# A change to a kernel

A Trainium2 kernel in Tile. Each change is traced through the code before it is run; then its result is given, and at the end why.

## The inputs

From the reference program:

~~~python
D_MODEL = 2048
BATCH = 1
SEQ = 256
DEPTH = 1
GRID_W = 64
CTX_LEN = 256
DA_HEADS = 8
DA_DH = 64
DA_DV = 2 * DA_DH
GLA_HEADS = 4
GLA_DK = 128
GLA_DV = 256
GLA_RANK = 16
GLA_TAU = 16.0
GLA_CHUNK = 64
PEER_HEADS = 8
PEER_NKEYS = 128
PEER_NEXP = PEER_NKEYS * PEER_NKEYS
PEER_DQ = 256
PEER_TOPK = 16
PEER_TOK_BLOCK = 128
Q_BLOCK = 128
ROPE_BASE = 10000.0
EPS = 1e-6
DA_QK_W = DA_HEADS * 2 * DA_DH
DA_V_W = DA_HEADS * DA_DV
GLA_QK_W = GLA_HEADS * GLA_DK
GLA_V_W = GLA_HEADS * GLA_DV
IN_WIDTHS = (DA_QK_W, DA_QK_W, DA_V_W, GLA_QK_W, GLA_QK_W, GLA_V_W, GLA_V_W, 2 * GLA_RANK, D_MODEL, D_MODEL)
IN_W = sum(IN_WIDTHS)
kernel_name = 'hybrid_diffattn_gla_peer_dit_block'
_drawn_inputs = setup_inputs
def setup_inputs(seed: int = 0) -> dict:
    key = jax.random.key(seed)
    ks = list(jax.random.split(key, 32))
    nrm = lambda shape, s: jax.random.normal(ks.pop(), shape, jnp.float32) * s
    D = D_MODEL
    return {
        'x': nrm((BATCH, SEQ, D), 1.0),
        'c': nrm((BATCH, D), 1.0),
        'ctx': nrm((BATCH, CTX_LEN, D), 1.0),
        'c_ctx': nrm((D,), 1.0),
        'ada_w': nrm((DEPTH, D, 6 * D), 0.5 * D ** -0.5),
        'ada_b': nrm((DEPTH, 6 * D), 0.01),
        'norm1_g': 1.0 + nrm((DEPTH, D), 0.02),
        'norm2_g': 1.0 + nrm((DEPTH, D), 0.02),
        'w_in': nrm((DEPTH, D, IN_W), D ** -0.5),
        'da_qn_g': 1.0 + nrm((DEPTH, DA_DH), 0.02),
        'da_kn_g': 1.0 + nrm((DEPTH, DA_DH), 0.02),
        'da_lam_q1': nrm((DEPTH, DA_DH), 0.1),
        'da_lam_k1': nrm((DEPTH, DA_DH), 0.1),
        'da_lam_q2': nrm((DEPTH, DA_DH), 0.1),
        'da_lam_k2': nrm((DEPTH, DA_DH), 0.1),
        'da_subln_g': 1.0 + nrm((DEPTH, DA_DV), 0.02),
        'gla_w2_f': nrm((DEPTH, GLA_RANK, GLA_QK_W), GLA_RANK ** -0.5),
        'gla_b_f': nrm((DEPTH, GLA_QK_W), 0.1),
        'gla_w2_b': nrm((DEPTH, GLA_RANK, GLA_QK_W), GLA_RANK ** -0.5),
        'gla_b_b': nrm((DEPTH, GLA_QK_W), 0.1),
        'gla_norm_g': 1.0 + nrm((DEPTH, GLA_DV), 0.02),
        'w_br_a': nrm((DEPTH, DA_V_W, D), DA_V_W ** -0.5),
        'w_br_b': nrm((DEPTH, GLA_V_W, D), GLA_V_W ** -0.5),
        'w_out': nrm((DEPTH, D, D), D ** -0.5),
        'peer_wq': nrm((DEPTH, D, PEER_HEADS * PEER_DQ), D ** -0.5),
        'peer_keys': nrm((DEPTH, PEER_HEADS, 2, PEER_NKEYS, PEER_DQ // 2), (PEER_DQ // 2) ** -0.5),
        'peer_u': nrm((DEPTH, PEER_NEXP, D), D ** -0.5),
        'peer_v': nrm((DEPTH, PEER_NEXP, D), 1.0),
    }
def setup_inputs(seed=0):
    import zlib
    import numpy as np
    out = dict(_drawn_inputs(seed))
    spreads = {}
    factors = {'norm1_g': 4.56,
     'da_qn_g': 8.0,
     'da_kn_g': 8.0,
     'da_lam_q1': 8.0,
     'da_lam_k1': 7.496,
     'da_lam_q2': 200.0,
     'da_lam_k2': 4.628,
     'da_subln_g': 180.339,
     'gla_b_f': 5.594,
     'gla_b_b': 5.371,
     'gla_norm_g': 18.993,
     'norm2_g': 21.846}
    for name, (base, spread) in spreads.items():
        noise = np.random.default_rng([zlib.crc32(name.encode()), seed]).standard_normal(out[name].shape)
        drawn = base * np.exp(spread * noise) if base else spread * noise
        out[name] = __import__('jax').numpy.asarray(drawn.astype(out[name].dtype))
    for name, factor in factors.items():
        out[name] = (out[name] * factor).astype(out[name].dtype)
    return out
~~~

## The kernel

This version passes the check below. Parts that the changes do not touch are left out, as marked.

~~~python
from contextlib import ExitStack
import concourse.bass as bass
import concourse.tile as tile
from concourse import mybir
from concourse._compat import with_exitstack
F32 = mybir.dt.float32
F32R = mybir.dt.float32r
U32 = mybir.dt.uint32
AF = mybir.ActivationFunctionType
OP = mybir.AluOpType
AX = mybir.AxisListType
PSUM = bass.MemoryType.PSUM
DRAM = bass.MemoryType.DRAM
D = 2048
T = 256
KT = 16
# ... lines 17 to 26 left out
class Stream:
    def __init__(self, nc, pool, blocks, nraw, nsplit, look, on_pool=(), whole=()):
        self.nc, self.pool, self.blocks, self.on_pool, self.whole = nc, pool, blocks, on_pool, whole
# ... lines 30 to 33 left out
    def later(self, f):
        self.pend.append(f)
    def flush(self):
        while self.pend:
            self.pend.pop(0)()
    def load_to(self, n):
        while self.d < min(n, len(self.blocks)):
            r = self.pool.tile([128, 1024], F32, name="wraw", bufs=self.nraw)
            self.nc.sync.dma_start(r, self.blocks[self.d])
            self.raw[self.d] = r
            self.d += 1
    def next(self):
        nc = self.nc
        while self.s < min(self.i + self.look, len(self.blocks)):
            self.load_to(self.s + self.nraw)
            r = self.raw.pop(self.s)
            if self.s in self.whole:
                self.parts[self.s] = (r, None)
                self.s += 1
                continue
            hi = self.pool.tile([128, 1024], F32R, name="whi", bufs=self.nsplit)
            lo = self.pool.tile([128, 1024], F32R, name="wlo", bufs=self.nsplit)
            nc.scalar.activation(hi, r, AF.Copy)
            e = nc.gpsimd if self.s in self.on_pool else nc.vector
            e.tensor_tensor(lo, r, hi.bitcast(F32), OP.subtract)
            self.parts[self.s] = (hi, lo)
            self.s += 1
        self.load_to(self.s + self.nraw)
        p = self.parts.pop(self.i)
        self.i += 1
        self.flush()
        return p
class Jobs:
    def __init__(self):
        self.lanes = {}
    def add(self, lane, gen, wait=1):
        self.lanes.setdefault(lane, []).append([wait, gen])
    def tick(self, n=1):
        for lane in list(self.lanes.values()):
            if lane:
                j = lane[0]
                j[0] -= n
                if j[0] <= 0:
                    try:
                        j[0] = next(j[1]) or 1
                    except StopIteration:
                        lane.pop(0)
# ... lines 81 to 87 left out
def block_kernel(ctx, tc, a, out, dbg=None):
    nc = tc.nc
    ctx.enter_context(tc.manual_schedule())
    V, S, G, PE = nc.vector, nc.scalar, nc.gpsimd, nc.tensor
    cst = ctx.enter_context(tc.tile_pool(name="cst", bufs=1))
    wpool = ctx.enter_context(tc.tile_pool(name="wpool", bufs=1))
    dram = ctx.enter_context(tc.tile_pool(name="dram", bufs=1, space=DRAM))
    wa, br = (lambda i: [a["w_a"][2 * i], a["w_a"][2 * i + 1]]), (lambda i: [a["w_br"][i]])
    blocks, on_pool = [], set()
    for i in range(49 + NGA):
        if i == 0 or (i < 25 and i % 3 != 0) or (25 <= i < 49 and (i - 25) % 6 < 3):
            on_pool |= {len(blocks) + 1} if i < 25 and i % 3 == 1 else {len(blocks), len(blocks) + 1}
        blocks += wa(i)
    for m in range(16):
        if m + NGA < 16:
            blocks += wa(49 + m + NGA)
        on_pool |= {len(blocks), len(blocks) + 2}
# ... lines 105 to 111 stand in the diff
    ccols = cst.tile([128, 2, KT], F32)
    nc.sync.dma_start(ccols, a["ccols"])
    K0 = cst.tile([128, C_END0], F32)
    ident = K0[:, C_ID:C_ID + 128]
    eps = cst.tile([128, 1], F32)
    V.memset(eps, EPS)
    one = cst.tile([128, 1], F32)
    V.memset(one, 1.0)
    def rsqrt(pool, v, shape, name, ytag=None, ttag=None):
        y = pool.tile(shape, F32, name=name + "y", tag=ytag or name + "y", bufs=1)
        t = pool.tile(shape, F32, name=name + "t", tag=ttag or name + "t", bufs=1)
        S.activation(t, v, AF.Ln, bias=eps[:, 0:1])
        S.activation(y, t, AF.Exp, scale=-0.5)
        V.scalar_tensor_tensor(t, v, EPS, y, op0=OP.add, op1=OP.mult)
        V.scalar_tensor_tensor(t, t, -0.5, y, op0=OP.mult, op1=OP.mult)
        V.scalar_tensor_tensor(y, t, 1.5, y, op0=OP.add, op1=OP.mult)
        return y
    def explog():
        S.preload_act_table_set("natural_log_exp_and_others")
    def split(hi, lo, x):
        S.activation(hi, x, AF.Copy)
        V.tensor_tensor(lo, x, hi.bitcast(F32), OP.subtract)
    nlam = cst.tile([128, 1], F32)
# ... lines 135 to 140 stand in the diff
    pst = ExitStack()
    ps = pst.enter_context(tc.tile_pool(name="ps1", bufs=1, space=PSUM))
    def sp(name):
        return ps.tile([128, 512], F32, name="sp", bufs=5)
# ... lines 145 to 150 stand in the diff
        nc.sync.dma_start(K0, a["consts0"])
        gs1 = p0.tile([128, KT, 2], F32)
        ada1 = p0.tile([128, 32, 2], F32)
        o2048 = p0.tile([128, 128], F32)
        G.memset(o2048, 1.0 / 2048)
        xs = p0.tile([128, KT, 512], F32)
        sc = p0.tile([128, 2, KT], F32)
        cm = p0.tile([128, KT, 128], F32R)
        G.memset(cm.bitcast(F32), 0.0)
# ... lines 160 to 165 stand in the diff
        V.tensor_tensor(cm[:, :, 2:4].rearrange("p k c -> p c k"), sc,
                        cm[:, :, 0:2].bitcast(F32).rearrange("p k c -> p c k"), OP.subtract)
        ss = sp("ss")
        acols = sp("acols")[:, 0:64].rearrange("p (a b) -> p a b", b=2)
        rows, normed = {}, [0]
        tot = p0.tile([128, 512], F32)
        def cols_job(g):
            r = rows.pop(g)
            for j in range(4):
                PE.matmul(acols[:, 4 * g + j, :], r[0:4, j * 128:(j + 1) * 128],
                          K0[0:4, C_SEL:C_SEL + 2], start=True, stop=True)
            yield 1
            c = slice(4 * g, 4 * g + 4)
            V.tensor_tensor(ada1[:, c], acols[:, c],
                            P[:, P_ADAB:P_ADAB + 32][:, c, None].to_broadcast([128, 4, 2]), OP.add)
            if g >= 4:
                k0 = 4 * g - 16
                V.scalar_tensor_tensor(gs1[:, k0:k0 + 4], ada1[:, c], 1.0,
                                       P[:, P_N1 + k0:P_N1 + k0 + 4][:, :, None].to_broadcast([128, 4, 2]),
                                       op0=OP.add, op1=OP.mult)
                jobs.add("h", h_job(k0), 1)
        def h_job(k0):
            while normed[0] < k0 + 4:
                yield 1
            for n in range(6):
                if n < 4:
                    k = k0 + n
# ... lines 193 to 195 left out
                if 1 <= n < 5:
                    S.activation(H[:, 0, k0 + n - 1], xs[:, k0 + n - 1], AF.Copy)
                if n >= 2:
                    k = k0 + n - 2
                    V.tensor_tensor(H[:, 1, k], xs[:, k], H[:, 0, k].bitcast(F32), OP.subtract)
                yield 1
        def norm_job():
            for k in range(0, KT, 4):
                nc.sync.dma_start(xs[:, k:k + 4, 0:256], a["ctx_t"][:, k:k + 4])
                nc.sync.dma_start(xs[:, k:k + 4, 256:512], a["x_t"][:, k:k + 4])
                yield 1
            yield 2
            for k in range(KT):
                if k == 0:
                    S.activation(tot, xs[:, 0], AF.Square)
                else:
                    sq = p0.tile([128, 512], F32, name="sq", bufs=2)
                    S.activation(sq, xs[:, k], AF.Square)
                    G.tensor_tensor(tot, tot, sq, OP.add)
                yield 1
            PE.matmul(ss, o2048, tot, start=True, stop=True)
            yield 1
            rstd = rsqrt(p0, ss, [128, 512], "n1")
            yield 2
            for k in range(0, KT, 2):
                G.tensor_tensor(xs[:, k:k + 2], xs[:, k:k + 2],
                                rstd[:, None, :].to_broadcast([128, 2, 512]), OP.mult)
                normed[0] = k + 2
                yield 1
        def lam_job():
            lamv = p0.tile([128, 4, 64], F32, name="lamv", tag="sq", bufs=2)
            nc.sync.dma_start(lamv, a["lam"][None].to_broadcast([128, 4, 64]))
            yield 4
            lsum = p0.tile([128, 2], F32)
            for i in range(2):
                V.scalar_tensor_tensor(lamv[:, 2 * i], lamv[:, 2 * i], 1.0, lamv[:, 2 * i + 1],
                                       op0=OP.mult, op1=OP.mult, accum_out=lsum[:, i:i + 1])
            S.activation(lsum, lsum, AF.Exp)
            V.tensor_tensor(nlam, lsum[:, 1:2], lsum[:, 0:1], OP.subtract)
# ... lines 235 to 238 left out
        for g in (0, 4, 1, 5, 2, 6, 3, 7):
            acc = ps.tile([128, 512], F32, name="acc", bufs=3)
            for q in range(8):
                hi, lo = A.next()
                for j in range(2):
                    k = q * 2 + j
                    c = slice(j * 512, (j + 1) * 512)
                    if lo is None:
                        PE.matmul(acc[0:4], cf[:, k], hi[:, c], start=False, stop=(k == KT - 1))
                    else:
                        PE.matmul(acc, cm[:, k], hi[:, c], start=(k == 0), stop=False)
                        PE.matmul(acc, cm[:, k], lo[:, c], start=False, stop=(k == KT - 1))
                jobs.tick()
            rows[g] = p0.tile([4, 512], F32, name="rows", bufs=1)
            S.activation(rows[g], acc[0:4], AF.Copy)
            jobs.add("cols", cols_job(g), 1)
        W.load_to(3)
        jobs.drain()
    if dbg:
        dbg("H", H.bitcast(F32).rearrange("p a k t -> p (a k t)"))
        if dbg.upto == 0:
            pst.close()
            mid.close()
            return
    yst = ExitStack()
    ypool = yst.enter_context(tc.tile_pool(name="ypool", bufs=1))
    o256 = ypool.tile([128, 128], F32)
    V.memset(o256, 1.0 / 256)
    YA = ypool.tile([128, 2, 8, 256], F32R)
    glr = ypool.tile([32, 512], F32)
    in2 = ExitStack()
    handoff = yst.enter_context(tc.tile_pool(name="handoff", bufs=1))
    ade = []
# ... lines 272 to 281 stand in the diff
                ade.append((cb, i, q, r))
                if len(ade) > 2:
                    ada2_sum(*ade.pop(0))
                yield wait[i % len(wait)]
            while ade:
                ada2_sum(*ade.pop(0))
                yield 1
        c = slice(i0, i1)
        V.tensor_tensor(gcols[:, c], gpart[:, c, 0], gpart[:, c, 1], OP.add)
        V.tensor_tensor(gcols[:, c], gcols[:, c], P[:, P_ADAB + 32:P_ADAB + 96][:, c], OP.add)
    def ada2_sum(cb, i, q, r):
        V.scalar_tensor_tensor(r, r, 1.0, cb, op0=OP.mult, op1=OP.mult, accum_out=gpart[:, i, q:q + 1])
    def product(c0, n, out_, rhs=None, nk=KT):
        acc = ps.tile([128, 512], F32, name="acc", bufs=3)
        for k in range(nk):
            if k % 8 == 0:
                hi, lo = W.next()
            h = hi[:, (k % 8) * 128:(k % 8) * 128 + 128]
            l = lo[:, (k % 8) * 128:(k % 8) * 128 + 128]
            src = H if rhs is None else rhs
            mh, ml = src[:, 0, k, c0:c0 + n], src[:, 1, k, c0:c0 + n]
            PE.matmul(acc[:, :n], h, mh, start=(k == 0), stop=False)
            PE.matmul(acc[:, :n], h, ml, start=False, stop=False)
            PE.matmul(acc[:, :n], l, mh, start=False, stop=(k == nk - 1))
            if (k + 1) % (1024 // n) == 0:
                jobs.tick()
        W.later(lambda: out_(acc))
    def da_values(pool, vt, vh, vl):
        p = sp("vt")
        for b in range(4):
            PE.transpose(p[:, b * 128:(b + 1) * 128], vt[:, b * 128:(b + 1) * 128], ident)
        yield 1
        S.activation(vh, p, AF.Copy)
        yield 1
        V.tensor_tensor(vl, p, vh.bitcast(F32), OP.subtract)
        yield
    def newton(t, v, y):
        V.scalar_tensor_tensor(t, v, EPS, y, op0=OP.add, op1=OP.mult)
        V.scalar_tensor_tensor(t, t, -0.5, y, op0=OP.mult, op1=OP.mult)
        V.scalar_tensor_tensor(y, t, 1.5, y, op0=OP.add, op1=OP.mult)
    def da_head(pool, j, tq, sq, sk, vh, vl):
        psk = sp("ssk")
        PE.matmul(psk, K[:, C_B64:C_B64 + 128], sk, start=True, stop=True)
        psq = sp("ssq")[:, 0:4]
        for b in range(2):
            PE.matmul(psq[:, 2 * b:2 * b + 2], sq[:, b * 128:(b + 1) * 128], K[:, C_BLK2:C_BLK2 + 2],
# ... lines 328 to 333 left out
        for v, y, t in ((psk, rk, tk_), (psq, rq, tq_)):
            S.activation(t, v, AF.Ln, bias=eps[:, 0:1])
# ... lines 336 to 341 left out
        V.tensor_scalar(rq, rq, 0.125, None, op0=OP.mult)
# ... lines 343 to 345 left out
        V.tensor_tensor(sw, sw, K[:, C_SIN:C_SIN + 256][:, None, :].to_broadcast([128, 2, 256]), OP.mult)
        yield 1
        V.tensor_tensor(xq, xq, K[:, C_COS:C_COS + 256][:, None, :].to_broadcast([128, 2, 256]), OP.mult)
# ... lines 349 to 353 left out
        ah = pool.tile([128, 4, 256], F32R, name="ah", bufs=1)
        al = pool.tile([128, 4, 256], F32R, name="al", bufs=1)
        sc, pt = {}, {}
        def scores(b):
            for m in range(2):
                s = sc[b, m] = sp("s")
                PE.matmul(s, tq[m * 64:m * 64 + 64, 512 + b * 128:640 + b * 128],
                          tq[m * 64:m * 64 + 64, 0:512], start=True, stop=True)
        def maxima(b):
            for m in range(2):
                V.reduce_max(mx[:, 2 * b + m:2 * b + m + 1], sc[b, m], axis=AX.X)
            c = slice(2 * b, 2 * b + 2)
            V.scalar_tensor_tensor(mx[:, c], mx[:, c], -1.0, rq[:, c], op0=OP.mult, op1=OP.mult)
        def exps(b):
            pt[b] = pool.tile([128, 2, 512], F32, name="pt", bufs=2)
            for m in range(2):
                i = 2 * b + m
                S.activation(pt[b][:, m], sc[b, m], AF.Exp, bias=mx[:, i:i + 1], scale=rq[:, i:i + 1],
                             accum_out=z[:, i:i + 1])
# ... lines 373 to 378 left out
        def turn(b):
            p = sp("at")
            for k in range(4):
                PE.transpose(p[:, k * 128:(k + 1) * 128], pt[b][:, 0, k * 128:(k + 1) * 128], ident)
# ... lines 383 to 393 left out
        p0 = turn(0)
        yield 1
        exps(1)
        c0, c1 = slice(0, 128), slice(128, 256)
        S.activation(ah[:, :, c0], p0, AF.Copy)
        yield 1
        combine(1)
        V.tensor_tensor(al[:, :, c0], p0, ah[:, :, c0].bitcast(F32), OP.subtract)
# ... lines 402 to 404 left out
        S.activation(ah[:, :, c1], p1, AF.Copy)
        yield 1
        V.tensor_tensor(al[:, :, c1], p1, ah[:, :, c1].bitcast(F32), OP.subtract)
        jobs.add("db", da_out(pool, j, ah, al, vh, vl), 1)
        yield
    def da_out(pool, j, ah, al, vh, vl):
        o = sp("o")[:, 0:256]
        for k in range(4):
            c = slice(k * 128, (k + 1) * 128)
            PE.matmul(o, vh[:, c], ah[:, k], start=(k == 0), stop=False)
            PE.matmul(o, vh[:, c], al[:, k], start=False, stop=False)
            PE.matmul(o, vl[:, c], ah[:, k], start=False, stop=(k == 3))
        yield 1
        so = pool.tile([128, 256], F32, name="so", bufs=1)
        S.activation(so, o, AF.Square)
        og = pool.tile([128, 256], F32, name="og", bufs=1)
        S.activation(og, o, AF.Copy, scale=sub8[:, 0:1])
        yield 1
        pm = sp("om")[:, 0:256]
        PE.matmul(pm, o128, so, start=True, stop=True)
# ... lines 425 to 428 left out
        S.activation(t, pm, AF.Ln, bias=eps[:, 0:1])
        S.activation(y, t, AF.Exp, scale=-0.5)
        V.tensor_scalar(v, pm, EPS, FMAX, op0=OP.add, op1=OP.min)
# ... lines 432 to 434 left out
        V.scalar_tensor_tensor(y, t, 1.5, y, op0=OP.add, op1=OP.mult)
        V.tensor_tensor(og, og, y, OP.mult)
        yield 1
        S.activation(YA[:, 0, j], og, AF.Copy)
        yield 1
        V.tensor_tensor(YA[:, 1, j], og, YA[:, 0, j].bitcast(F32), OP.subtract)
        yield
    ev = handoff
    def da_units(pool, j):
        t = {}
        def v_out(acc):
            vt = ev.tile([128, 512], F32, name="vt", bufs=2)
            S.activation(vt, acc, AF.Copy)
# ... lines 448 to 451 left out
        def k_out(acc):
# ... lines 453 to 455 left out
            S.activation(t["sk"], acc, AF.Square)
            S.activation(t["tq"][:, 0:512], acc, AF.Copy, scale=P[:, P_KG:P_KG + 1])
        def q_out(acc):
            t["sq"] = pool.tile([128, 256], F32, name="sq", bufs=2)
            S.activation(t["sq"], acc[:, 0:256], AF.Square)
            S.activation(t["tq"][:, 512:768], acc[:, 0:256], AF.Copy, scale=P[:, P_QG:P_QG + 1])
            jobs.add("da", da_head(pool, j, t["tq"], t["sq"], t["sk"], t["vh"], t["vl"]), 1)
        product(0, 512, v_out)
        product(0, 512, k_out)
        product(256, 256, q_out)
    def gla_head(pool, h, kt, qt, vts, gr):
# ... lines 467 to 471 left out
        def values(u):
            pv[u] = sp("vn")
            for b in range(4):
                PE.transpose(pv[u][:, b * 128:(b + 1) * 128], vts[u][:, b * 128:(b + 1) * 128], ident)
        def values_copy(u):
            S.activation(vn[:, :, u * 128:(u + 1) * 128], pv[u].rearrange("p (b v) -> p b v", b=4), AF.Copy)
        def gate_in(d):
            z[d] = sp("z")
            PE.matmul(z[d], w2[:, d, h * 128:(h + 1) * 128], glr, start=True, stop=True)
        def gate_exp(d):
            e[d] = big("e", "X")
            S.activation(e[d], z[d], AF.Abs, bias=bcol[d])
# ... lines 484 to 487 left out
        def gate_ln(d):
            S.activation(e[d], e[d], AF.Ln, bias=one[:, 0:1])
        def gate_sum(d):
            V.tensor_tensor(la[d], la[d], e[d], OP.subtract)
            bt[d] = pool.tile([128, 512], F32, name="bt", bufs=2)
            r = slice(None, None, 1 if d == 0 else -1)
            V.tensor_tensor_scan(bt[d][:, r], KG[:, C_SMF:C_SMF + 512], la[d][:, r], 0.0, op0=OP.mult, op1=OP.add)
        qi, ki, ks, dec = {}, {}, {}, {}
        def decays(d):
# ... lines 497 to 501 left out
            ks[d] = big("k_st", "X")
# ... lines 503 to 505 left out
            V.tensor_tensor(ks[d].rearrange("p (c t) -> p c t", c=8), last.to_broadcast([128, 8, 64]), b3,
                            OP.subtract)
# ... lines 508 to 515 left out
        def inner(d):
            if d == 0:
                att[0] = sp("att").rearrange("p (d b i) -> p d b i", d=2, b=2)
            for b in range(2):
                c = slice(b * 128, (b + 1) * 128)
                PE.matmul(att[0][:, d, b], ki[d][:, c], qi[d][:, c], start=True, stop=True)
        def inner_mask():
            for d in range(2):
                m = KG[:, (C_MF, C_MB)[d]:(C_MF, C_MB)[d] + 128].bitcast(U32)
                V.copy_predicated(am[:, d], m[:, None, :].to_broadcast([128, 2, 128]), att[0][:, d])
            V.tensor_tensor(am[:, 0], am[:, 0], am[:, 1], OP.add)
        kn, pk = {}, {}
        def turn(d):
            pk[d] = sp("kn")
            for b in range(4):
                c = slice(b * 128, (b + 1) * 128)
                PE.transpose(pk[d][:, c], ks[d][:, c], ident)
        def turn_copy(d):
            kn[d] = big("kn", "Y")
            S.activation(kn[d], pk[d], AF.Copy)
        order = {0: list(range(8)), 1: [3, 2, 1, 0, 7, 6, 5, 4]}
        states, cur, pst_ = {0: {}, 1: {}}, {}, {}
        def state_mm(d, i0):
            p = pst_[d, i0] = [sp("st") for _ in range(2)]
# ... lines 540 to 551 left out
                new = pool.tile([128, 256], F32, name="S", bufs=10)
# ... lines 553 to 616 left out
        o = sp("go")
        first = True
        for u in range(2):
            for b in range(2):
                PE.matmul(o[:, u * 256 + b * 128:u * 256 + b * 128 + 128], vn[:, 2 + b, u * 128:(u + 1) * 128],
                          am[:, 0, b], start=first, stop=False, skip_group_check=True)
                first = False
            for d in range(2):
                for c in range(4):
                    PE.matmul(o[:, u * 256 + c * 64:u * 256 + c * 64 + 64],
                              states[d][4 + c][:, u * 128:(u + 1) * 128], qi[d][:, c * 64:c * 64 + 64],
                              start=False, stop=(d == 1 and c == 3), skip_group_check=True)
        yield 1
        so = big("gso", "X")
        S.activation(so, o, AF.Square)
# ... lines 632 to 636 left out
        pm = sp("gm")[:, 0:256]
# ... lines 638 to 642 left out
        S.activation(t, pm, AF.Ln, bias=eps[:, 0:1])
        S.activation(y, t, AF.Exp, scale=-0.5)
        yield 1
        newton(t, pm, y)
        V.tensor_tensor(og, og, y[:, None, :].to_broadcast([128, 2, 256]), OP.mult)
        yield 1
        yh, yl = (YB[:, i, 2 * h:2 * h + 2] for i in range(2))
        S.activation(yh, og, AF.Copy)
        yield 1
        V.tensor_tensor(yl, og, yh.bitcast(F32), OP.subtract)
        yield
    def gla_units(h, start):
        t = {"v": []}
        def k_out(acc):
            t["k"] = ev.tile([128, 512], F32, name="kt", bufs=2)
            S.activation(t["k"], acc, AF.Copy)
        def v_out(acc):
            vt = ev.tile([128, 512], F32, name="vt", bufs=2)
            S.activation(vt, acc, AF.Copy)
            t["v"].append(vt)
        def q_out(acc):
            t["q"] = ev.tile([128, 256], F32, name="qt", bufs=2)
            S.activation(t["q"], acc[:, 0:256], AF.Copy, scale=128.0 ** -0.5)
            t["r"] = ev.tile([128, 2, 256], F32, name="gr", bufs=2)
        def r_out(u, acc):
            S.activation(t["r"][:, u], acc[:, 0:256], AF.Copy)
            if u:
                S.activation(t["r"], t["r"], AF.Silu)
                explog()
                start(h, t["k"], t["q"], t["v"], t["r"])
        product(0, 512, k_out)
        product(0, 512, v_out)
        product(0, 512, v_out)
        product(256, 256, q_out)
        product(256, 256, lambda acc: r_out(0, acc))
        product(256, 256, lambda acc: r_out(1, acc))
    explog()
    with tc.tile_pool(name="dapool", bufs=1) as pool:
# ... lines 681 to 687 left out
        product(0, 512, lambda acc: S.activation(glr, acc[0:32], AF.Copy))
        for j in range(8):
            da_units(pool, j)
        held = []
        gla_units(0, lambda *t: held.append(t))
        W.flush()
# ... lines 694 to 716 left out
    def gate(m):
        def out_(acc):
            GA[m] = gapool.tile([128, 256], F32, name="ga", bufs=NGA + 2)
            S.activation(GA[m], acc[:, 0:256], AF.Copy)
        product(256, 256, out_)
# ... lines 722 to 724 left out
    if dbg:
        dbg("YA", YA.bitcast(F32).rearrange("p a k t -> p (a k t)"))
        dbg("YB", YB.bitcast(F32).rearrange("p a k t -> p (a k t)"))
        dbg("gcols", gcols[:, 0:NADA2])
        if dbg.upto == 1:
            in2.close()
            pst.close()
            yst.close()
            mid.close()
            return
    in2.close()
# ... lines 736 to 751 stand in the diff
                S.activation(ga, ga, AF.Sigmoid)
                t["z"] = pool.tile([128, 256], F32, name="zt", bufs=2)
                V.tensor_tensor(t["z"], acc[:, 0:256], ga, OP.mult)
            def g_out(acc, t=t):
                t["g"] = pool.tile([128, 256], F32, name="gb", bufs=2)
                S.activation(t["g"], acc[:, 0:256], AF.Sigmoid)
            def b_out(acc, m=m, t=t):
                V.tensor_tensor(t["g"], acc[:, 0:256], t["g"], OP.mult)
                V.tensor_tensor(t["z"], t["z"], t["g"], OP.add)
                split(H[:, 0, m, 0:256], H[:, 1, m, 0:256], t["z"])
            product(0, 256, a_out, YA, 8)
            product(256, 256, g_out)
# ... lines 764 to 839 stand in the diff
    A0 = act_a.tile([128, 128 - NB, T], F32)
    tst = ExitStack()
    tk = tst.enter_context(tc.tile_pool(name="tk", bufs=1))
    keys = tk.tile([128, 16, 128], F32)
    nc.scalar.dma_start(keys, a["keys_t"])
    top = tk.tile([128, 2, 128], F32)
    I1 = tk.tile([128, 2, 128], F32)
    I2 = tk.tile([128, 2, 128], F32)
    io16 = K0[:, C_IOTA:C_IOTA + 16]
    def best16(vals, idx, x):
        V.max(vals[:, 0:8], x)
        V.max_index(idx[:, 0:8], vals[:, 0:8], x)
        V.match_replace(out=x, in_to_replace=vals[:, 0:8], in_values=x, imm_value=-FMAX)
        V.max(vals[:, 8:16], x)
        V.max_index(idx[:, 8:16], vals[:, 8:16], x)
    def score(h, q):
        p = sp("sc")
# ... lines 857 to 862 left out
        S.activation(s.rearrange("p a k -> p (a k)"), p, AF.Copy)
        jobs.add("route", route(h, s), 1)
        yield
    def route(h, s):
        for b in range(2):
# ... lines 868 to 875 left out
            V.tensor_tensor(cand, v[:, 0][:, :, None].to_broadcast([128, 16, 16]),
                            v[:, 1][:, None, :].to_broadcast([128, 16, 16]), OP.add)
# ... lines 878 to 886 left out
            for i, dst in ((0, I1), (1, I2)):
                oh = tk.tile([128, 16, 16], F32, name="oh", bufs=2)
                V.tensor_tensor(oh, pf[:, i][:, :, None].to_broadcast([128, 16, 16]),
                                io16[:, None, :].to_broadcast([128, 16, 16]), OP.is_equal)
                V.tensor_tensor(oh, oh, il[:, i][:, None, :].to_broadcast([128, 16, 16]), OP.mult)
                V.reduce_sum(dst[:, b, 16 * h:16 * h + 16], oh, axis=AX.X)
                yield 1
    def weigh():
# ... lines 895 to 898 left out
        V.tensor_tensor(t4, t4, m[:, :, :, None].to_broadcast([128, 2, 8, 16]), OP.subtract)
# ... lines 900 to 903 left out
        V.reduce_sum(z, t4, axis=AX.X)
        V.reciprocal(z, z)
        V.tensor_tensor(t4, t4, z[:, :, :, None].to_broadcast([128, 2, 8, 16]), OP.mult)
        yield 3
        p = sp("tt")
        p2 = sp("tt")
        for b in range(2):
            PE.transpose(p[:, b * 128:(b + 1) * 128], I1[:, b], ident)
            PE.transpose(p[:, 256 + b * 128:256 + (b + 1) * 128], I2[:, b], ident)
            PE.transpose(p2[:, b * 128:(b + 1) * 128], top[:, b], ident)
        S.activation(I1T, p[:, 0:256], AF.Copy)
        S.activation(I2T, p[:, 256:512], AF.Copy)
        S.activation(GT, p2[:, 0:256], AF.Copy)
        yield
    for h in range(8):
        qs = []
        def q_out(acc, h=h, qs=qs):
            q = tk.tile([128, 256], F32, name="q", bufs=4)
            S.activation(q, acc[:, 0:256], AF.Copy)
            qs.append(q)
# ... lines 924 to 931 stand in the diff
    A1 = None
    pool = None
    park = dram.tile([(G1 - G0) // 2, 128, 512], F32)
    def act(i, n=1):
        t, j = (A0, i) if i < 128 - NB else (A1, i - 128 + NB)
        return t[:, j:j + n].rearrange("p a t -> p (a t)")
    def experts_in(i0, out_):
        acc = ps.tile([128, 512], F32, name="acc", bufs=3)
        for i in range(2):
            o = acc[:, i * 256:(i + 1) * 256]
            for k in range(KT):
                if k % 8 == 0:
                    hi, lo = W.next()
                c = slice((k % 8) * 128, (k % 8) * 128 + 128)
                PE.matmul(o, hi[:, c], H2[:, 0, k], start=(k == 0), stop=False)
                PE.matmul(o, hi[:, c], H2[:, 1, k], start=False, stop=False)
                PE.matmul(o, lo[:, c], H2[:, 0, k], start=False, stop=(k == KT - 1))
                if k % 4 == 3:
                    jobs.tick()
        W.later(lambda: out_(i0, acc))
# ... lines 952 to 969 left out
    def gains(pool, n):
        oh1, oh2, gp = {}, {}, {}
        def marks1(t0):
            oh1[t0] = pool.tile([128, n, 128], F32, name="oh1", bufs=3)
            V.tensor_tensor(oh1[t0], iota[:, None, :].to_broadcast([128, n, 128]),
                            I1T[:, t0:t0 + n][:, :, None].to_broadcast([128, n, 128]), OP.is_equal)
        def marks2(t0):
            oh2[t0] = pool.tile([128, n, 128], F32, name="oh2", bufs=2)
            for t in range(n):
                G.tensor_scalar(oh2[t0][:, t], iota, I2T[:, t0 + t:t0 + t + 1], None, op0=OP.is_equal)
                S.activation(oh1[t0][:, t], oh1[t0][:, t], AF.Copy, scale=GT[:, t0 + t:t0 + t + 1])
        def join(t0):
            o1, o2 = oh1.pop(t0), oh2.pop(t0)
            p = gp[t0] = sp("G")[:, 0:n * 128].rearrange("p (t i) -> p t i", t=n)
            for t in range(n):
                PE.matmul(p[:, t], o2[:, t], o1[:, t], start=True, stop=True)
        def apply(t0):
            p = gp.pop(t0)
# ... lines 988 to 992 left out
        for m in range(T // n + 3):
            for f, lag in ((marks1, 0), (apply, 3), (join, 2), (marks2, 1)):
                if 0 <= m - lag < T // n:
# ... lines 996 to 999 left out
    W.flush()
# ... lines 1001 to 1003 left out
    A1 = act_b.tile([128, NB, T], F32)
    with tc.tile_pool(name="gpool", bufs=1, side="right") as pool:
        jobs.add("gains", gains(pool, 2))
        for i in range(G0, G1, 2):
            experts_in(i, out_park)
        W.flush()
        jobs.drain()
    with tc.tile_pool(name="lpool", bufs=1, side="right") as pool:
        jobs.add("fetch", fetch())
        for i in range(G1, 128, 2):
            experts_in(i, out_last)
        W.flush()
    h2st.close()
# ... lines 1017 to 1027 stand in the diff
        lo = pool.tile([128, T], F32R, name="alo", bufs=3)
        split(hi, lo, act(i))
        parts[i] = (hi, lo)
    part(0)
    for i in range(128):
        if i + 1 < 128:
            part(i + 1)
# ... lines 1035 to 1055 stand in the diff
    c = np.ascontiguousarray
    def ktiles(w):
        n = w.shape[1] // 128
        return w.reshape(-1, 8, 128, n, 128).transpose(3, 0, 2, 1, 4).reshape(n, -1, 128, 1024)
    def cols(v):
        return v.reshape(-1, 128).T
    r = {}
    ada = A["ada_w"][0]
    r["ada1"] = c(ada[:, :4096].reshape(8, 2, 128, 2, 4, 512).transpose(4, 3, 0, 2, 1, 5).reshape(64, 128, 1024))
    r["ada2"] = c(ada[:, 4096:].T.reshape(64, 128, 2048))
    w = A["w_in"][0]
    at, offs = 0, {}
    for nme, n in (("dq", 1024), ("dk", 1024), ("dv", 1024), ("gq", 512), ("gk", 512), ("gv", 1024),
                   ("gr", 1024), ("glr", 32), ("ga", 2048), ("gb", 2048)):
        offs[nme] = at
        at += n
    starts = [offs["glr"]]
    for j in range(8):
        starts += [offs[n] + 128 * j for n in ("dv", "dk", "dq")]
    for h in range(4):
        starts += [offs["gk"] + 128 * h, offs["gv"] + 256 * h, offs["gv"] + 256 * h + 128,
                   offs["gq"] + 128 * h, offs["gr"] + 256 * h, offs["gr"] + 256 * h + 128]
    starts += [offs["ga"] + 128 * m for m in range(16)] + [offs["gb"] + 128 * m for m in range(16)]
# ... lines 1079 to 1094 stand in the diff
    r["params"] = c(np.concatenate([
        cols(A["norm1_g"][0]), cols(A["norm2_g"][0]), cols(A["ada_b"][0]), two(A["da_qn_g"][0]),
        two(A["da_kn_g"][0]), cols(A["da_subln_g"][0]), cols(A["gla_b_f"][0]), cols(A["gla_b_b"][0]),
        cols(A["gla_norm_g"][0])], 1))
    k0, k, kg = (np.zeros((128, n), np.float32) for n in (C_END0, C_END, C_END2))
    p = np.arange(128)
    k0[:, C_ID:C_ID + 128] = np.eye(128)
    k0[:, C_IOTA:C_IOTA + 128] = p[None]
    k0[:, C_SEL:C_SEL + 2] = p[:, None] % 2 == np.arange(2)[None]
    same = p[:, None] // 64 == p[None] // 64
    k[:, C_B64:C_B64 + 128] = same / 64
    kg[:, C_MF:C_MF + 128] = same & (p[None] >= p[:, None])
    kg[:, C_MB:C_MB + 128] = same & (p[None] <= p[:, None])
    k[:, C_BLK2:C_BLK2 + 2] = (p[:, None] // 64 == np.arange(2)[None]) / 64
    kg[:, C_SMF:C_SMF + 512] = np.arange(512) % 64 != 0
    f = np.float32
    inv = f(10000.0) ** (-np.arange(0, 32, 2, dtype=f) / f(32))
    t = np.arange(256)
    pos = np.stack([t // 64, t % 64]).astype(f)
    ang = pos[(p % 64) // 32] * inv[p % 16][:, None]
    k[:, C_COS:C_COS + 256] = np.cos(ang)
    k[:, C_SIN:C_SIN + 256] = np.sin(ang) * np.where(p % 32 < 16, -1, 1)[:, None]
# ... lines 1117 to 1130 stand in the diff
~~~

## The check

Each version is built for the chip and then run in the instruction-level simulator with its race detector on. The run must end, and the outputs must be finite and agree with the reference within bounds. A version can fail by a data race, a semaphore race, a deadlock, NaN or inf, wrong values, a read of memory that it has not written, or a refusal by the build. The simulator fills memory that was never written with NaN and refuses most reads of bytes that still belong to an earlier tile. Tile gives a tile its slot at its first write; tiles of one tag take their slots in the order in which the code first writes them, while other ready work may be reordered; a deadlock over slots is found when the kernel is built.

## Change 1, to the kernel above

~~~diff
--- before.py
+++ after.py
@@ -105,7 +105,7 @@
         blocks += br(2 * m) + wa(65 + m) + br(2 * m + 1)
     blocks += [a["w_o"][i] for i in range(32)]
     on_pool |= set(range(len(blocks), len(blocks) + 32 + 2 * G0))
-    blocks += ([a["w_q"][i] for i in range(32)] + [a["u"][i] for i in range(256)]
+    blocks += ([a["w_q"][i] for i in (0, 2, 1, *range(3, 32))] + [a["u"][i] for i in range(256)]
                + [a["v"][i, :, q * 1024:(q + 1) * 1024] for i in range(128) for q in range(2)])
     W = Stream(nc, wpool, blocks, 3, 3, 2, on_pool)
     jobs = Jobs()
@@ -135,6 +135,7 @@
     mid = ExitStack()
     hpool = mid.enter_context(tc.tile_pool(name="hpool", bufs=1))
     H = hpool.tile([128, 2, KT, 512], F32R)
+    scd = dram.tile([16, 128], F32)
     P = hpool.tile([128, P_END], F32)
     gcols = hpool.tile([128, 64], F32)
     gpart = hpool.tile([128, 64, 2], F32)
@@ -145,6 +146,8 @@
     with ExitStack() as st:
         p0 = st.enter_context(tc.tile_pool(name="p0", bufs=1))
         whole = {i for i in range(64) if i % 8 in (2, 5)}
+        crow = p0.tile([16, 128], F32, name="crow", tag="sq", bufs=2)
+        nc.scalar.dma_start(crow, a["c_row"])
         A = Stream(nc, p0, [a["ada1"][i] for i in range(64)], 5, 4, 3, (), whole)
         A.load_to(5)
         nc.sync.dma_start(P, a["params"])
@@ -160,6 +163,8 @@
         cf = p0.tile([128, KT, 4], F32)
         G.memset(cf, 0.0)
         S.activation(sc, ccols, AF.Silu)
+        S.activation(crow, crow, AF.Silu)
+        nc.scalar.dma_start(scd, crow)
         explog()
         V.tensor_copy(cf[:, :, 0:2].rearrange("p k c -> p c k"), sc)
         S.activation(cm[:, :, 0:2].rearrange("p k c -> p c k"), sc, AF.Copy)
@@ -272,10 +277,7 @@
     def ada2_job(apool, i0, i1, wait):
         for q in range(2):
             cb = apool.tile([128, 1024], F32, name="cb")
-            nc.sync.dma_start(cb, a["c_row"][None, q * 1024:(q + 1) * 1024].to_broadcast([128, 1024]))
-            yield 2
-            S.activation(cb, cb, AF.Silu)
-            explog()
+            nc.sync.dma_start(cb, scd.rearrange("a b -> (a b)")[None, q * 1024:(q + 1) * 1024].to_broadcast([128, 1024]))
             for i in range(i0, i1):
                 r = apool.tile([128, 1024], F32, name="a2", bufs=3)
                 nc.sync.dma_start(r, a["ada2"][i, :, q * 1024:(q + 1) * 1024])
@@ -736,16 +738,9 @@
     ap2 = ExitStack()
     jobs.add("ada", ada2_job(ap2.enter_context(tc.tile_pool(name="apool2", bufs=1)), NADA2, 64, (5,)))
     with tc.tile_pool(name="mpool", bufs=1) as pool:
-        gT = pool.tile([16, 128], F32)
-        gd = dram.tile([2, 16, 128], F32)
         for m in range(16):
             if m + NGA < 16:
                 gate(m + NGA)
-            if m == 1:
-                p = sp("gT")
-                PE.transpose(p[0:16, 0:128], gcols[:, 0:16], ident)
-                S.activation(gT, p[0:16, 0:128], AF.Copy)
-                nc.sync.dma_start(gd[0], gT)
             t = {}
             def a_out(acc, m=m, t=t):
                 ga = GA.pop(m)
@@ -764,76 +759,55 @@
             product(0, 256, b_out, YB, 8)
         W.flush()
         jobs.drain()
-        p = sp("gT")
-        PE.transpose(p[0:16, 0:128], gcols[:, 48:64], ident)
-        gT2 = pool.tile([16, 128], F32)
-        S.activation(gT2, p[0:16, 0:128], AF.Copy)
-        nc.sync.dma_start(gd[1], gT2)
     ap2.close()
     yst.close()
-    x2d = dram.tile([128, 2, D], F32)
+    x2d = dram.tile([128, KT, T], F32)
     tab = ctx.enter_context(tc.tile_pool(name="tab", bufs=1, side="right"))
     h2st = ExitStack()
     hp2 = h2st.enter_context(tc.tile_pool(name="hp2", bufs=1, side="right"))
     I1T = tab.tile([128, T], F32)
     I2T = tab.tile([128, T], F32)
     GT = tab.tile([128, T], F32)
+    g2 = tab.tile([128, KT], F32)
     H2 = hp2.tile([128, 2, KT, T], F32R)
+    V.tensor_copy(g2, gcols[:, 48:64])
     with tc.tile_pool(name="xpool", bufs=1) as pool:
-        x2 = pool.tile([128, 2, D], F32)
-        nc.scalar.dma_start(x2, a["x"].rearrange("b p d -> p b d"))
-        g1b = pool.tile([128, D], F32)
-        nc.scalar.dma_start(g1b, gd[0].rearrange("a b -> (a b)")[None].to_broadcast([128, D]))
+        x2 = pool.tile([128, KT, T], F32)
+        nc.scalar.dma_start(x2, a["x_t"])
         gs2 = pool.tile([128, KT], F32)
         V.scalar_tensor_tensor(gs2, gcols[:, 32:48], 1.0, P[:, P_N2:P_N2 + 16], op0=OP.add, op1=OP.mult)
-        ssq = pool.tile([128, 2, 4], F32)
-        for n in range(4):
-            acc = [sp("wo") for _ in range(2)]
-            for q in range(8):
-                hi, lo = W.next()
-                for j in range(2):
-                    k = q * 2 + j
-                    h, l = hi[:, j * 512:(j + 1) * 512], lo[:, j * 512:(j + 1) * 512]
-                    for b in range(2):
-                        zh, zl = (H[:, i, k, b * 128:(b + 1) * 128] for i in range(2))
-                        PE.matmul(acc[b], zh, h, start=(k == 0), stop=False)
-                        PE.matmul(acc[b], zh, l, start=False, stop=False)
-                        PE.matmul(acc[b], zl, h, start=False, stop=(k == KT - 1))
-            def x_out(n=n, acc=acc):
-                for b in range(2):
-                    c = slice(n * 512, n * 512 + 512)
-                    t = pool.tile([128, 512], F32, name="t", bufs=2)
-                    V.tensor_tensor(t, acc[b], g1b[:, c], OP.mult)
-                    V.tensor_tensor(x2[:, b, c], x2[:, b, c], t, OP.add)
-                    S.activation(t, x2[:, b, c], AF.Square, accum_out=ssq[:, b, n:n + 1])
-            W.later(x_out)
+        o2048 = pool.tile([128, 128], F32)
+        V.memset(o2048, 1.0 / 2048)
+        tot = pool.tile([128, T], F32)
+        sq = {}
+        def x_out(m, acc):
+            V.scalar_tensor_tensor(x2[:, m], acc[:, 0:256], gcols[:, m:m + 1], x2[:, m], op0=OP.mult, op1=OP.add)
+            if m == 0:
+                S.activation(tot, x2[:, m], AF.Square)
+            else:
+                sq[m] = pool.tile([128, T], F32, name="sq", bufs=2)
+                S.activation(sq[m], x2[:, m], AF.Square)
+                if m < KT - 1:
+                    G.tensor_tensor(tot, tot, sq[m], OP.add)
+        for m in range(KT):
+            product(0, 256, lambda acc, m=m: x_out(m, acc))
         W.flush()
-        nc.sync.dma_start(x2d, x2)
-        ms = pool.tile([128, 2], F32)
-        V.reduce_sum(ms, ssq, axis=AX.X)
-        V.tensor_scalar(ms, ms, 1.0 / D, None, op0=OP.mult)
-        rs = rsqrt(pool, ms, [128, 2], "n2")
-        xn = pool.tile([128, 2, D], F32)
-        for b in range(2):
-            for q in range(4):
-                c = slice(q * 512, q * 512 + 512)
-                V.tensor_scalar(xn[:, b, c], x2[:, b, c], rs[:, b:b + 1], None, op0=OP.mult)
-        hts = {}
+        nc.scalar.dma_start(x2d, x2)
+        ss = sp("ss")[:, 0:256]
+        PE.matmul(ss, o2048, tot, start=True, stop=False)
+        PE.matmul(ss, o2048, sq[KT - 1], start=False, stop=True)
+        rs = rsqrt(pool, ss, [128, T], "n2")
+        hs = {}
         for k in range(KT + 1):
             if k < KT:
-                if k % 2 == 0:
-                    p = sp("xt")
-                pk = p[:, (k % 2) * 256:(k % 2) * 256 + 256]
-                for b in range(2):
-                    PE.transpose(pk[:, b * 128:(b + 1) * 128], xn[:, b, k * 128:(k + 1) * 128], ident)
-                t = hts[k] = pool.tile([128, 256], F32, name="ht", bufs=3)
-                V.tensor_scalar(t, pk, gs2[:, k:k + 1], gcols[:, 16 + k:17 + k], op0=OP.mult, op1=OP.add)
-                S.activation(H2[:, 0, k], t, AF.Copy)
+                hs[k] = pool.tile([128, T], F32, name="hs", bufs=3)
+                V.scalar_tensor_tensor(hs[k], x2[:, k], gs2[:, k:k + 1], rs, op0=OP.mult, op1=OP.mult)
+                S.activation(H2[:, 0, k], hs[k], AF.Identity, bias=gcols[:, 16 + k:17 + k])
             if k > 0:
-                V.tensor_tensor(H2[:, 1, k - 1], hts.pop(k - 1), H2[:, 0, k - 1].bitcast(F32), OP.subtract)
+                V.scalar_tensor_tensor(H2[:, 1, k - 1], hs.pop(k - 1), gcols[:, 15 + k:16 + k],
+                                       H2[:, 0, k - 1].bitcast(F32), op0=OP.add, op1=OP.subtract)
     mid.close()
     if dbg:
-        dbg("x2", x2d.rearrange("p a d -> p (a d)"))
         dbg("h2", H2.bitcast(F32).rearrange("p a k t -> p (a k t)"))
     NB = 32
     act_a = ctx.enter_context(tc.tile_pool(name="act_a", bufs=1))
@@ -924,8 +898,20 @@
             if len(qs) == 2:
                 jobs.limit("route", 4)
                 jobs.add("score", score(h, qs))
-        for i in range(2):
-            product(0, 256, q_out, H2)
+        if h == 0:
+            acc = [ps.tile([128, 512], F32, name="acc", bufs=3)[:, 0:256] for i in range(2)]
+            for k0 in (0, 8):
+                w = [W.next() for i in range(2)]
+                for k in range(8):
+                    c = slice(k * 128, (k + 1) * 128)
+                    for i, (hi, lo) in enumerate(w):
+                        PE.matmul(acc[i], hi[:, c], H2[:, 0, k0 + k], start=(k0 + k == 0), stop=False)
+                        PE.matmul(acc[i], lo[:, c], H2[:, 0, k0 + k], start=False, stop=False)
+                        PE.matmul(acc[i], hi[:, c], H2[:, 1, k0 + k], start=False, stop=(k0 + k == KT - 1))
+            W.later(lambda acc=acc, q_out=q_out: [q_out(o) for o in acc])
+        else:
+            for i in range(2):
+                product(0, 256, q_out, H2)
     W.flush()
     jobs.limit("score", 0)
     jobs.add("route", weigh())
@@ -1017,11 +1003,10 @@
     pst.close()
     ps = ctx.enter_context(tc.tile_pool(name="ps2", bufs=1, space=PSUM))
     pool = ctx.enter_context(tc.tile_pool(name="vpool", bufs=1, side="right"))
-    acc = [[ps.tile([128, 512], F32, name=f"y{b}{n}") for n in range(4)] for b in range(2)]
-    xr = pool.tile([128, 2, D], F32)
-    nc.scalar.dma_start(xr, x2d)
-    gb = pool.tile([128, D], F32)
-    nc.scalar.dma_start(gb, gd[1].rearrange("a b -> (a b)")[None].to_broadcast([128, D]))
+    banks = [ps.tile([128, 512], F32, name=f"y{n}") for n in range(8)]
+    acc = [b[:, c:c + 256] for b in banks for c in (0, 256)]
+    x2 = pool.tile([128, KT, T], F32)
+    nc.scalar.dma_start(x2, x2d)
     parts = {}
     def part(i):
         hi = pool.tile([128, T], F32R, name="ahi", bufs=3)
@@ -1035,21 +1020,15 @@
         ah, al = parts.pop(i)
         for q in range(2):
             hi, lo = W.next()
-            for b in range(2):
-                c = slice(b * 128, (b + 1) * 128)
-                for j in range(2):
-                    o, d = acc[b][2 * q + j], slice(j * 512, (j + 1) * 512)
-                    PE.matmul(o, ah[:, c], hi[:, d], start=(i == 0), stop=False)
-                    PE.matmul(o, ah[:, c], lo[:, d], start=False, stop=False)
-                    PE.matmul(o, al[:, c], hi[:, d], start=False, stop=(i == 127))
-    for n in range(4):
-        c = slice(n * 512, (n + 1) * 512)
-        for b in range(2):
-            t = pool.tile([128, 512], F32, name="yt", bufs=2)
-            V.tensor_tensor(t, acc[b][n], gb[:, c], OP.mult)
-            e = G if b else V
-            e.tensor_tensor(t, t, xr[:, b, c], OP.add)
-            nc.sync.dma_start(out[b, :, c], t)
+            for m in range(8 * q, 8 * q + 8):
+                c = slice((m % 8) * 128, (m % 8) * 128 + 128)
+                for n, (w, m_) in enumerate(((hi, ah), (hi, al), (lo, ah))):
+                    PE.matmul(acc[m], w[:, c], m_, start=(i == 0 and n == 0 and m % 2 == 0),
+                              stop=(i == 127 and n == 2), skip_group_check=True)
+                if i == 127:
+                    y = pool.tile([128, T], F32, name="y", bufs=4)
+                    V.scalar_tensor_tensor(y, acc[m], g2[:, m:m + 1], x2[:, m], op0=OP.mult, op1=OP.add)
+                    nc.sync.dma_start(out[m], y)
 def layout(i):
     import numpy as np
     A = {k: np.asarray(v) for k, v in i.items()}
@@ -1079,16 +1058,15 @@
     w = np.concatenate([w[:, s:s + 128] for s in starts], 1)
     r["w_a"] = c(ktiles(w).reshape(162, 128, 1024))
     r["w_br"] = c(np.stack([ktiles(A["w_br_a"][0])[:, 0], ktiles(A["w_br_b"][0])[:, 0]], 1).reshape(32, 128, 1024))
-    r["w_o"] = c(A["w_out"][0].reshape(8, 2, 128, 4, 512).transpose(3, 0, 2, 1, 4).reshape(32, 128, 1024))
+    r["w_o"] = c(ktiles(A["w_out"][0]).reshape(32, 128, 1024))
     r["w_q"] = c(ktiles(A["peer_wq"][0]).reshape(32, 128, 1024))
     r["u"] = c(A["peer_u"][0].reshape(128, 128, 2, 8, 128).transpose(0, 2, 4, 3, 1).reshape(256, 128, 1024))
     r["v"] = c(A["peer_v"][0].reshape(128, 128, 2048))
     r["keys_t"] = c(A["peer_keys"][0].reshape(16, 128, 128).transpose(2, 0, 1))
-    r["x"] = c(A["x"][0].reshape(2, 128, 2048))
     r["x_t"] = c(A["x"][0].T.reshape(16, 128, 256).transpose(1, 0, 2))
     r["ctx_t"] = c(A["ctx"][0].T.reshape(16, 128, 256).transpose(1, 0, 2))
     r["ccols"] = c(np.stack([cols(A["c"][0]), cols(A["c_ctx"])], 1))
-    r["c_row"] = c(A["c"][0])
+    r["c_row"] = c(A["c"][0].reshape(16, 128))
     r["lam"] = c(np.stack([A[n][0] for n in ("da_lam_q1", "da_lam_k1", "da_lam_q2", "da_lam_k2")]))
     r["w2f"], r["w2b"] = c(A["gla_w2_f"][0]), c(A["gla_w2_b"][0])
     two = lambda v: np.concatenate([v, v])[:, None]
@@ -1117,14 +1095,15 @@
     r["consts0"], r["consts"], r["consts2"] = k0, k, kg
     return r
 def kernel(**inputs):
+    import numpy as np
     import concourse.bacc as bacc
     from concourse.bass_utils import run_bass_kernel_spmd
     arrays = layout(inputs)
     nc = bacc.Bacc("TRN2", target_bir_lowering=False, num_devices=1)
     a = {n: nc.dram_tensor(n, v.shape, mybir.dt.from_np(v.dtype), kind="ExternalInput").ap()
          for n, v in arrays.items()}
-    out = nc.dram_tensor("out", (2, 128, D), F32, kind="ExternalOutput").ap()
+    out = nc.dram_tensor("out", (KT, 128, T), F32, kind="ExternalOutput").ap()
     with tile.TileContext(nc) as tc:
         block_kernel(tc, a, out)
     r = run_bass_kernel_spmd(nc, [arrays], core_ids=[0])
-    return r.results[0]["out"].reshape(1, T, D)
+    return np.ascontiguousarray(r.results[0]["out"].reshape(D, T).T).reshape(1, T, D)
~~~

### Trace

1. The diff, hunk by hunk.
   - Blocks: the first `w_q` blocks are streamed as 0, 2, 1, 3.
   - `scd`: a new DRAM tile [16,128].
   - Prologue: `crow` [16,128] in p0, tag "sq", bufs 2, loaded on the scalar queue. Silu is applied and it is stored to `scd`.
   - `ada2_job`: `cb` is read from `scd`; its Silu, `explog()` and `yield 2` go.
   - Gate section: `gT`, `gd`, `gT2` and two "gT" PSUM tiles go.
   - xpool: x2 becomes [128,16,256] with features on partitions. The output projection runs through `product`, and the norm statistic comes from a matmul with `o2048`. H2 is written without transposes. `g2` [128,16] is added in tab.
   - Query, head 0: two accumulators are interleaved.
   - vpool: eight banks are cut into 16 halves. The gate uses `g2`, and output goes to `out[m]`.
   - Layout and host: `w_o`, `c_row`, `x`, and the shape of `out`.

2. `w_q` order. `ktiles` gives index 2n+half. The stream is (n0,h0), (n1,h0), (n0,h1), (n1,h1). At `k0`=0 the list `w` holds n0 and n1 of half 0, and at `k0`=8 those of half 1. `acc[i]` pairs with n=i, and `H2[:, 0, k0 + k]` carries the matching rows. The three terms hi·H2hi, lo·H2hi and hi·H2lo are complete. Start falls at k0+k=0 and stop at 15, in separate banks.

3. Can two held blocks exhaust `nsplit`=3? Let B be the first block.
   - Before the loop, B is already split. The first `next` splits B+1 and the second splits B+2, which reuses the slot of B-1. The readers of B-1 are already issued.
   - The third `next` splits B+3 into B's slot, after every `k0`=0 matmul has been issued. The fourth uses B+1's slot, also already read.
   - There is no cycle. "acc" has 3 slots: two are held and the next product takes the third. Its first `W.next()` flushes both `q_out` calls. The q tag has bufs=4, and the default arguments bind `acc` and `q_out`.

4. `crow`. It is first written by `nc.scalar.dma_start(crow, a["c_row"])` with a (16,128) source. Silu follows in place, then the store to `scd`, all before `explog()`. Tag "sq" has two slots of 2048 bytes. `crow` holds one until the store ends, and later `sq` and `lamv` tiles come after it in the code. Nothing on the path of the store waits for them, so it closes as a plain wait.

5. `scd` readers. The flat order of [16,128] is c's own order, so `[None, q * 1024:(q + 1) * 1024]` gives silu(c) at the same indices as before. The DRAM write is on the ACT queue and the read on SP. The Trainium skill's DMA page says queues do not order such DMAs and only the completion semaphore does. Both accesses name the tile `scd`, whose write precedes the read in the code, so the dependency is tracked and a wait is generated.

6. Does q=1 overwrite `cb` early? `while ade:` stands inside the q loop, so all V reads of the first `cb` are issued before the second DMA. Tile "a2" has 3 slots. On the third append `ada2_sum` consumes the first, and the fourth DMA takes that slot. The SP queue may block there, but V needs only DMAs issued earlier. No Silu remains in the job, so dropping its `explog()` loses nothing.

7. Gate columns. `x_out` uses `gcols[:, m:m+1]`, the same 0:16 that was transposed before. Columns 48:64 come from the second and third jobs, both finished before `V.tensor_copy(g2, ...)`. `g2` lives in tab, which outlasts `mid.close()`. Growth is 64 bytes a partition. Several pools at the peak are partly left out, so the total cannot be formed.

8. Projection. `ktiles(w_out)` gives block 2m+half with hi[p, (k%8)*128+col] = w[k*128+p, m*128+col]. `product(0, 256, ...)` reads H[:, :, k, 0:256], which `b_out` wrote for all 16 m by the end of `W.flush()`. Output is [feature, token]. 16 products of 2 blocks use 32 blocks, the same number as 4·8. `x_t` is [p,k,t] of x transposed, matching x2. The STT has one PSUM input, one SBUF input and a pointer scalar, which is within the one-PSUM-input rule.

9. Sum of squares. At m=0 `tot` is written by Square. For m=1..14 the Pool adds `sq[m]`, and `sq[15]` stays for the second matmul. `sq[15]` takes the slot of `sq[13]`, whose add is already in the code. `W.flush()` runs `x_out(15)` before `PE.matmul(ss, ...)`. 1/2048 times the sum over partitions and 16 tiles is the mean over 2048 features, replicated on every partition. `rsqrt` reads `ss` as one PSUM operand with SBUF y.

10. H2. hs = x2·gs2·rs. The high part is Identity(hs + shift), with bias column 16+k. The low part for k-1 uses `gcols[:, 15 + k:16 + k]`, the same column. The expression (hs+shift)-hi matches `op0=add, op1=subtract`. At k=16 only the low part of 15 runs. `hs` has 3 slots with two live. `x2d` is stored from the finished x2 before the pool closes, and nothing writes x2 afterwards.

11. Final accumulators. Eight [128,512] fp32 tiles fill the 8 banks after `pst.close()`. At i=0, m=0 the start flag clears bank 0's bits and writes columns 0:256. m=1 has start False on columns 256:512, where the bits are clear. By the Trainium skill's PSUM page it therefore overwrites, and its next two matmuls add. m=2 starts bank 1. At q=1, m=8 starts bank 4 and m=15 lands in bank 7. Nothing starts again for i≥1, so no partial sum is dropped. This is the page's idiom of first_mm on only the first matmul of a bank, with disjoint columns.

12. Does V's read of acc[0] at i=127 collide with PE writing acc[1] in the same bank? The page says different columns of one bank still collide. Both are slices of one tile `y0`, and same-bank pairs of two engines within a tensor are serialized. PE for m=1 waits for the V read of m=0. That V read depends only on work earlier in the code, m=0's matmuls, `g2` and x2 among it, so no cycle forms. The early stop of m=0 has no effect on bits, and `skip_group_check=True` covers both halves.

13. Operands and output. v block (i,q) has experts on partitions, and `w[:, c]` gives features q*1024+(m%8)*128 as stationary. ah/al [expert, token] stream. The terms are hi·ah, hi·al and lo·ah. y = acc·g2[m]+x2[m] goes to `out[m]`, and `reshape(D, T).T` restores (T,D). `y` has 4 slots, each freed by its DMA. x2 is filled from `x2d`, written in step 10 with the same shape. vpool swaps 16+8+4 KiB for 16+4 KiB.

14. Rebound names (`x2`, `tot`, `sq`, `ss`, `acc`, `o2048`): the closures `norm_job` and `x_out` have finished before each rebinding. Printed uses of `gd` and `a["x"]` are all removed.

15. Weighing. No fault was found. The riskiest access is the shared bank in the last stage: half initialisation is closed by `start=(i == 0 and n == 0 and m % 2 == 0)` with m ascending, and the read beside a write by bank-level ordering within `banks[n]`. The residue is the 64 bytes of `g2` at an unseen peak and lines left out. The forecast is that the version passes.

Verdict before the run: it passes the check (chance of passing: 88 in 100).

### Result

The version passed the check.

## Why change 1 passed

A near version deadlocked:

~~~text
DeadlockException: Deadlock detected!
Tile y0_21609 (needed by I-21643, InstMatmult from kernel.py::1025) is waiting for a slot of tag 'y0' (without tag= or offset=, a tile's tag is its name) of pool 'ps2' (bufs=1); all of that tag's slots are held by y0_21608.
Tile whi_21698 (needed by I-21700, InstActivation from kernel.py::56) is waiting for a slot of tag 'whi' (without tag= or offset=, a tile's tag is its name) of pool 'wpool' (bufs=3); all of that tag's slots are held by whi_21566, whi_21634, whi_21664.
[cut]
~~~

From that version to this one:

~~~diff
--- before.py
+++ after.py
@@ -1004,5 +1004,6 @@
     ps = ctx.enter_context(tc.tile_pool(name="ps2", bufs=1, space=PSUM))
     pool = ctx.enter_context(tc.tile_pool(name="vpool", bufs=1, side="right"))
-    acc = [ps.tile([128, 512], F32, name=f"y{n}")[:, c:c + 256] for n in range(8) for c in (0, 256)]
+    banks = [ps.tile([128, 512], F32, name=f"y{n}") for n in range(8)]
+    acc = [b[:, c:c + 256] for b in banks for c in (0, 256)]
     x2 = pool.tile([128, KT, T], F32)
     nc.scalar.dma_start(x2, x2d)
~~~

The easiest place to break is the final accumulation: sixteen 256-column accumulators live through all 128 trips, in eight banks. `banks = [ps.tile([128, 512], F32, name=f"y{n}") for n in range(8)]` makes eight tiles, and `acc = [b[:, c:c + 256] for b in banks for c in (0, 256)]` cuts each into two views.

The near version called `ps.tile` inside the comprehension over both n and c. That made sixteen tiles for eight one-slot tags. Its message names the pair: `y0_21609` waits for tag `y0` (bufs=1), held by `y0_21608`. By the code, the first matmul of m=1 needs the slot of m=0. That accumulator is still written at i=127 and read after it, and those matmuls come later in the code. The full `whi` slots are likely the stream backing up behind the stuck matmuls.

With a shared tile, correct sums rest on `start=(i == 0 and n == 0 and m % 2 == 0)`. By the Trainium skill's PSUM page, one first_mm clears the whole bank's bits, so the odd half overwrites and then adds. A start on the odd half would drop the even half's partial sum at the next add (not run).

The trace in hindsight. Steps 11 and 12 decided it: one start per bank, and both halves being "slices of one tile `y0`". The trace used that fact for bank ordering and did not name the slot deadlock that separate tiles would cause. The result settles the doubt over the 64 bytes of `g2`, whose peak could not be formed, and, for the simulator, the tracked order between the `scd` write and read, which step 5 took from how tiles are tracked. The left-out lines in step 15 did no harm in this run. It says nothing about the chip.

To carry over. When accumulators that live through a whole loop are packed two to a PSUM bank in disjoint columns, check that each bank is one `tile()` call sliced into views rather than two calls on a one-slot tag, and that no matmul but the first issued in that bank × quadrant sets start.
